# A change to a kernel

A Trainium2 kernel in raw Bass. Each change is traced through the code before it is run; then its result is given, and at the end why.

## The inputs

From the reference program:

~~~python
D_MODEL = 2048
BATCH = 1
SEQ = 512
DEPTH = 1
HEAD_DIM = 64
N_HEADS_A = 16
N_HEADS_B = 16
N_KV_B = 2
REP_B = N_HEADS_B // N_KV_B
D_A = N_HEADS_A * HEAD_DIM
D_B = N_HEADS_B * HEAD_DIM
D_KV_B = N_KV_B * HEAD_DIM
D_MIX = D_A + D_B
IN_COLS = 3 * D_A + D_B + 2 * D_KV_B
N_ALIBI = N_HEADS_A + N_HEADS_B
DILATED_CFG = ((128, 1), (512, 4), (2048, 16))
SWA_WINDOW = 128
BLK = 128
D_FF = -(-(8 * D_MODEL) // (3 * 256)) * 256
EPS = 1e-6
kernel_name = "hybrid_dilated_swa_sink_alibi"
_drawn_inputs = setup_inputs
def setup_inputs(seed: int = 0) -> dict:
    key = jax.random.key(seed)
    ks = jax.random.split(key, 12)
    f32 = jnp.float32
    x = jax.random.normal(ks[0], (BATCH, SEQ, D_MODEL), f32)
    attn_norm = 1.0 + 0.05 * jax.random.normal(ks[1], (DEPTH, D_MODEL), f32)
    w_in = jax.random.normal(ks[2], (DEPTH, D_MODEL, IN_COLS), f32) * D_MODEL ** -0.5
    sinks = 0.5 * jax.random.normal(ks[3], (DEPTH, N_HEADS_B), f32)
    out_norm_a = 1.0 + 0.05 * jax.random.normal(ks[4], (DEPTH, D_A), f32)
    out_norm_b = 1.0 + 0.05 * jax.random.normal(ks[5], (DEPTH, D_B), f32)
    w_out = jax.random.normal(ks[6], (DEPTH, D_MIX, D_MODEL), f32) * D_MIX ** -0.5
    ffn_norm = 1.0 + 0.05 * jax.random.normal(ks[7], (DEPTH, D_MODEL), f32)
    w_gate = jax.random.normal(ks[8], (DEPTH, D_MODEL, D_FF), f32) * D_MODEL ** -0.5
    w_up = jax.random.normal(ks[9], (DEPTH, D_MODEL, D_FF), f32) * D_MODEL ** -0.5
    w_down = jax.random.normal(ks[10], (DEPTH, D_FF, D_MODEL), f32) * D_FF ** -0.5
    final_norm = 1.0 + 0.05 * jax.random.normal(ks[11], (D_MODEL,), f32)
    return {"x": x, "attn_norm": attn_norm, "w_in": w_in, "sinks": sinks,
            "out_norm_a": out_norm_a, "out_norm_b": out_norm_b, "w_out": w_out,
            "ffn_norm": ffn_norm, "w_gate": w_gate, "w_up": w_up, "w_down": w_down,
            "final_norm": final_norm}
def setup_inputs(seed=0):
    import zlib
    import numpy as np
    out = dict(_drawn_inputs(seed))
    spreads = {}
    factors = {}
    for name, (base, spread) in spreads.items():
        noise = np.random.default_rng([zlib.crc32(name.encode()), seed]).standard_normal(out[name].shape)
        drawn = base * np.exp(spread * noise) if base else spread * noise
        out[name] = __import__('jax').numpy.asarray(drawn.astype(out[name].dtype))
    for name, factor in factors.items():
        out[name] = (out[name] * factor).astype(out[name].dtype)
    return out
~~~

## The kernel

This version passes the check below. Parts that the changes do not touch are left out, as marked.

~~~python
import numpy as np
import concourse.bass as bass
from concourse import mybir
from concourse.alu_op_type import AluOpType as ALU
ACT = mybir.ActivationFunctionType
AX_X = mybir.AxisListType.X
F32 = mybir.dt.float32
F32R = mybir.dt.float32r
BYTES = 4
P = 128
SEQ = 512
D = 2048
DH = 64
HEADS = 16
# ... lines 15 to 19 left out
NT = SEQ // P
KD = D // P
NC = D // SEQ
PAIRS = HEADS // 2
# ... lines 24 to 33 left out
U_OUT = U_PAIR + PAIR_U * (PAIRS - 1)
U_DOWN = U_OUT + 64
TILES = FF // P
# ... lines 37 to 44 left out
DOUBLES = KD // 4
QUAD = 7
HALF = SEQ // 2
RING_T = 3
ALL_T = DOUBLES * TILES
FIRST = [(0, 0), (0, 1), (0, 2), (1, 0), (1, 1), (1, 2), (0, 3), (1, 3)]
MIX_PLACE = (1, 3, 2, 0)
LOOP_G = 6
BANK_Q, BANK_K, BANK_QB = 6, 4, 1
BANK_S = (2, 3)
BANK_PT, BANK_O = 5, 7
BANK_SQ = (5, 2)
BANK_G = (0, 4, 6, 1)
BANK_X = (2, 3, 5, 7)
BANK_SET = (BANK_G, BANK_X)
X_PARTS = ((0, 1), (1, 2), (2, 3), (3, 4), (4, 5), (5, 6), (6, 8), (8, 10), (10, 12), (12, 14), (14, 16))
X_ORDER = ("x0", "w0", "x1", "x2", "x3", "w1", "x4", "x5", "w2", "x6", "w3", "x7", "x8", "w4", "x9", "w5", "x10", "w6", "w7")
HEAD_START = (("h", 0), ("w", 0), ("h", 1), ("h", 2), ("h", 3), ("w", 1), ("h", 4), ("h", 5), ("w", 2), ("h", 6), ("h", 7),
              ("w", 3), ("h", 8), ("h", 9), ("w", 4), ("h", 10), ("h", 11), ("w", 5), ("h", 12), ("h", 13), ("w", 6), ("h", 14),
              ("h", 15), ("w", 7), ("f", 0), ("f", 1), ("f", 2), ("s", 0), ("s", 1))
CB_KB, CB_VB = 3 * PAIRS, 3 * PAIRS + 1
BANK_KB, BANK_VB = 2, 3
V1, V5, V6, V7, V3, V2, V4 = range(7)
V_UNITS = 28
# ... lines 69 to 75 stand in the diff
LAST_BANK = (0, 4, 6, 1, 2, 3, 5, 7)
FAST = 7
FAST_U = 2 * FAST
FAST_SUMS = 8
FAST_FROM = "xxyzyxz"
FAST_BANK = ((0, 4), (6, 1))
P5, P6, P7, P3, P1, P4, P2 = range(FAST)
SLOTS = (("S", 0), ("S", 1), ("P", 0), ("S", 2), ("P", 1), ("S", 3), ("P", 2), ("S", 4), ("P", 3), ("S", 5),
         ("P", 4), ("S", 6), ("P", 5), ("S", 7), ("P", 6), ("S", 8), ("P", 7), ("S", 9), ("S", 10), ("P", 8),
         ("S", 11), ("P", 9), ("S", 12), ("P", 10), ("S", 13), ("P", 11), ("P", 12), ("P", 13), ("P", 14), ("P", 15))
PRODUCTS = [(1, 6, 0, 0), (4, 0, 0, 1), (0, 4, 1, 0), (6, 3, 1, 1), (2, 5, 2, 0), (3, 1, 2, 1), (5, 2, 3, 0)]
BOTH, CROSS, OTHER, SPREAD = 0, 1, 2, 3
SEVEN = [(0, 4, 4), (6, 3, 5), (5, 2, 6), (2, 5, 1), (3, 1, 2), (1, 6, 0), (4, 0, 3)]
SEVEN_BANK = (0, 4, 6, 1, 2, 3, 5)
WIDE_ORDER = ((("both", 0, QUAD), ("low", 0, QUAD)), (("low", 0, QUAD), ("both", 0, QUAD)),
              (("both", 0, QUAD), ("low", 0, QUAD)), (("low", 0, 4), ("both", 0, QUAD), ("low", 4, QUAD)))
POSTS = 5
BANK_R2 = 7
SPREAD_T = 25
S_A = [(3, 2, 0, 0, 512, 768), (2, 3, 0, 0, 384, 384), (0, 3, 384, 0, 128, 0), (1, 2, 0, 0, 256, 128)]
S_B = [(0, 2, 0, 0, 128, 0), (1, 2, 128, 0, 256, 128), (2, 3, 0, 128, 256, 384), (3, 3, 256, 256, 256, 640)]
E_A = {b: (e, k0) for b, _, _, k0, _, e in S_A}
E_B = {b: (e, k0) for b, _, _, k0, _, e in S_B}
PT_A = [[(0, (0, 1, 2, 3), 0)], [(1, (1, 2, 3), 0), (3, (3,), 384)], [(2, (2, 3), 0)]]
# ... lines 100 to 106 stand in the diff
        size = int(np.prod(shape[1:])) * BYTES
        t = nc.alloc_sbuf_tensor_at(name, shape, dt, offset=place)
        if at is None:
            spot[0] = place + (size + 31) // 32 * 32
        assert place + size <= nc.sbuf_usable_end, name
        ends[name] = place + size
        return t
# ... lines 114 to 120 stand in the diff
    half = sb("half", [P, 8])
    tick = sb("tick", [P, 20])
    sums = sb("sums", [P, NT, NC])
    total = sb("total", [P, NT])
    mean = sb("mean", [P, 8])
    ssq = sb("ssq", [P, 8])
    inv = sb("inv", [P, 8])
    neg_gain = sb("neg_gain", [P, KD])
    r2_sign = sb("r2_sign", [P, NT])
    place_w = spot[0]
    spot[0] += 1024
    raw = sb("raw", [P, RING, UNIT])
    w_hi = sb("w_hi", [P, RING, UNIT], F32R)
    w_lo = sb("w_lo", [P, RING, UNIT], F32R)
    place_x = spot[0]
# ... lines 136 to 141 stand in the diff
    act_hi = sb("act_hi", [P, 4, SEQ], F32R)
    act_lo = sb("act_lo", [P, 4, SEQ], F32R)
# ... lines 144 to 149 stand in the diff
    k_both = {"A": [sb(f"kA_both{h}", [P, SEQ], F32R) for h in range(2)], "B": [sb("kB_both", [P, SEQ], F32R)] * 2}
    k_lo = {g: [sb(f"k{g}_lo{h}", [P, SEQ], F32R) for h in range(2)] for g in "AB"}
    v_both = {g: sb(f"v{g}_both", [P, NT, 4, DH], F32R) for g in "AB"}
    o_low = sb("o_low", [P, SEQ])
    dist = sb("dist", [P, SEQ])
    lnm = sb("lnm", [P, SEQ])
    band = sb("band", [P, 2 * P], at=place_w)
    bias = sb("bias", [P, SEQ])
    probs = [sb(f"probs{i}", [P, 10 * P]) for i in range(2)]
    pt_hi = sb("pt_hi", [P, 2, SEQ], F32R)
    pt_lo = sb("pt_lo", [P, 2, SEQ], F32R)
    squares = sb("squares", [P, SEQ])
    sq_sum = {"A": sb("sq_a", [P, SEQ]), "B": sb("sq_b", [P, SEQ])}
    r_bc = sb("r_bc", [P, SEQ])
    low = sb("low", [P, 16])
    place_z, place_b = place_g + 4096, ends["bias"]
    x_row = [sb(f"x_row{t}", [P, D], at=at) for t, at in enumerate((place_z, place_b + 12288) * 2)]
    v_x = [sb(f"v_x{u}", [P, 2, SEQ], at=place_b + 4096 * u) for u in range(4)]
    v_y = [sb(f"v_y{u}", [P, 2, SEQ], at=at) for u, at in enumerate((ends["qB_both1"], ends["kB_both"], ends["proj1"]))]
    v_z = [sb(f"v_z{u}", [P, 2, SEQ], at=at) for u, at in enumerate((place_z + 8192, ends["qA_both1"], place_z, place_z + 4096))]
    vf_hi = [sb(f"vf_hi{q}", [P, SEQ], F32R, at=ends["kA_lo1"] + 2048 * q) for q in range(4)]
    vf_lo = [sb(f"vf_lo{q}", [P, SEQ], F32R, at=at)
# ... lines 172 to 192 left out
    s_two = [sb(f"s_two{j}", [P, QUAD, 2, HALF], F32R, at=places_s[j]) for j in range(KD // 2)]
    s_hi = [s_two[j][:, :, 0, :] for j in range(KD // 2)]
    s_lo = [s_two[j][:, :, 1, :] for j in range(KD // 2)]
# ... lines 196 to 230 left out
    x_loaded = [sem(f"x_loaded{i}") for i in range(len(X_PARTS))]
    row_loaded = [sem(f"row_loaded{t}") for t in range(NT)]
    x_moved = [sem(f"x_moved{n}") for n in range(NC)]
    consts_loaded, ident_loaded, ones_done, gains_loaded = sem("consts_loaded"), sem("ident_loaded"), sem("ones_done"), sem("gains_loaded")
    xt_ready, xt_hi_done, xt_lo_done = sem("xt_ready"), sem("xt_hi_done"), sem("xt_lo_done")
# ... lines 236 to 250 left out
    s_ready, bias_done, low_done, sunk = sem("s_ready"), sem("bias_done"), sem("low_done"), sem("sunk")
    exp_done, sink_done, den_done, inv_den_done = sem("exp_done"), sem("sink_done"), sem("den_done"), sem("inv_den_done")
    p_ready, pt_ready, pt_hi_done, pt_lo_done = sem("p_ready"), sem("pt_ready"), sem("pt_hi_done"), sem("pt_lo_done")
    pv_done, o_low_done, o_sq_done, o_taken, sq_added = sem("pv_done"), sem("o_low_done"), sem("o_sq_done"), sem("o_taken"), sem("sq_added")
    ssq_ready, ssq_summed, act_hi_done, act_lo_done = sem("ssq_ready"), sem("ssq_summed"), sem("act_hi_done"), sem("act_lo_done")
    grp_ready, grp_taken, y_done = sem("grp_ready"), sem("grp_taken"), sem("y_done")
    gs_done, silu_done, act_done = sem("gs_done"), sem("silu_done"), sem("act_done")
    s_raw_done, s_sum_done, s_hi_done, s_lo_done = sem("s_raw_done"), sem("s_sum_done"), sem("s_hi_done"), sem("s_lo_done")
    t_loaded = [sem(f"t_loaded{r}") for r in range(RING_T)]
    t_sum_done, t_hi_done, t_lo_done, t_used = sem("t_sum_done"), sem("t_hi_done"), sem("t_lo_done"), sem("t_used")
    prod_ready, bank_taken, folded, post_done = sem("prod_ready"), sem("bank_taken"), sem("folded"), sem("post_done")
    gu_stored = sem("gu_stored")
    gu_loaded = [sem(f"gu_loaded{k}") for k in range(CHUNK)]
    tables_loaded = sem("tables_loaded")
    neg_gain_done, sign_done = sem("neg_gain_done"), sem("sign_done")
    neg_done, gfin_loaded = sem("neg_done"), sem("gfin_loaded")
    scaled, stored = sem("scaled"), sem("stored")
    raw_x, raw_y, raw_z = ([sem(f"fast_{b}_loaded{u}") for u in range(2)] for b in "xyz")
    f_sum_done, f_hi_done, f_lo_done, f_used = sem("f_sum_done"), sem("f_hi_done"), sem("f_lo_done"), sem("f_used")
    a_sum_done, a_hi_done, a_lo_done = sem("a_sum_done"), sem("a_hi_done"), sem("a_lo_done")
    kept, seeded, joined = sem("kept"), sem("seeded"), sem("joined")
    last_ready, gained, scaled_act = sem("last_ready"), sem("gained"), sem("scaled_act")
# ... lines 273 to 279 stand in the diff
        return {"q": 0, "k": PAIRS, "qb": 2 * PAIRS}[kind] + p
    def u_pair(p):
        return U_FIRST if p == 0 else U_PAIR + PAIR_U * (p - 1)
    def v_sum_count(j):
        return j - 3 if j < 16 else j - 11
    def v_first(u):
        return (v_y[0], v_y[1], v_y[2], v_z[1])[u], (raw_vy[0], raw_vy[1], raw_vy[2], raw_vz[1])[u]
    def v_second(u):
        return v_y[u % 3], raw_vy[u % 3], 16 * (2 + u // 3)
    def z_count(u, b):
        return 16 * (b + (u == 1))
    def v_source(j):
        p, u = j // 4, j % 4
        if p == V1:
            return v_first(u)[0]
        if p == V7:
            return v_second(u)[0]
        return v_z[u] if p in (V3, V2) else v_x[u]
    def x_part_of(far, half, u):
        return x_first[:, 8 * far + 2 * u:8 * far + 2 * u + 2, HALF * half:HALF * half + HALF]
    def v_kept5(tp):
        return x_first[:, 2 * tp:2 * tp + 2, 0:HALF]
# ... lines 302 to 304 left out
    def kv_of(a):
        return a // (PAIRS // 2)
# ... lines 307 to 353 left out
    def place_of(i, j):
        return FIRST[j] if isinstance(i, int) and i == 0 and j < 8 else (LOOP_G * i + j // DOUBLES, j % DOUBLES)
    def used_by(i, gj):
        return (7, 8)[gj] if isinstance(i, int) and i == 0 and gj < 2 else 4 * (LOOP_G * i + gj) + 4
    def taken_by(i, gj):
        g = LOOP_G * i + gj
        return 4 * (g + 1) if isinstance(g, int) and g < 2 else 14 * g - 6
    def half_banks(gj, which):
        return bank[BANK_SET[gj % 2][which]][:, :].rearrange("p (a c) -> p a c", c=HALF)
    def double_loads(r, g, d):
        four = t_raw[r][:, :, :, :].rearrange("p a q c -> p (a q c)")
        for i, at in ((0, 0), (1, 7 * HALF)):
            yield (four[:, at:at + SEQ], w_gu[bass.ds(g, 1), d, i, :, :].rearrange("o p c -> (o p) c"))
    @block.sync
    def _(sp):
        def load(u4, s, src, first=False):
            if not first:
                sp.wait_ge(w_lo_done, 4 * u4 - 3 + s)
            sp.dma_start(raw[:, s, :], src).then_inc(raw_loaded[s], 16)
        def tall(cb, j):
            return w_in[bass.ds(cb, 1), j, :, :].rearrange("o p c -> (o p) c")
        for what in X_ORDER:
# ... lines 376 to 381 stand in the diff
                load(m // 4, m % 4, tall((CB_KB, CB_VB)[m % 2], m // 2), first=m < 4)
        def load_unit_in(unit):
            p = 0 if unit < U_PAIR else 1 + (unit - U_PAIR) // PAIR_U
            c, j = (unit - u_pair(p)) // 4, unit % 4
            load(unit // 4, j, tall(col_in(("q", "k", "qb")[c], p), j))
        def load_v(dst, loaded, rows, n, u):
            row = 1024 * (rows - 1) + 256 * u
            sp.dma_start(dst[:, :, :], w_v[row:row + 256, 512 * (n - 1):512 * n].rearrange("(k p) c -> p k c", p=P)).then_inc(loaded, 16)
        def load_row(t):
            if t >= 2:
                sp.wait_ge(sq_done, t - 1)
            sp.dma_start(x_row[t][:, :], x2[P * t:P * (t + 1), :]).then_inc(row_loaded[t], 16)
        load_v(v_y[0], raw_vy[0], 1, 1, 0)
        load_v(v_y[1], raw_vy[1], 1, 1, 1)
        load_unit_in(8)
        load_v(v_y[2], raw_vy[2], 1, 1, 2)
        load_v(v_z[1], raw_vz[1], 1, 1, 3)
        load_v(v_x[0], raw_vx[0], 1, 2, 0)
        load_row(0)
        load_unit_in(9)
        load_v(v_x[1], raw_vx[1], 1, 2, 1)
        load_row(1)
# ... lines 404 to 454 left out
        def load_gu(i, k):
            src = gu_mid[8 * i + k, :, :]
# ... lines 457 to 483 left out
        for s in range(4, 32):
# ... lines 485 to 488 left out
            if s in (8, 11, 18, 25):
                n = (8, 11, 18, 25).index(s)
                sp.wait_ge(x_moved[n], X_SPILLED)
                sp.dma_start(x_res[:, :, 512 * n:512 * (n + 1)],
                             x_mid[:, 512 * n:512 * (n + 1)].rearrange("(t p) c -> p t c", p=P)).then_inc(x_moved[n], 16)
# ... lines 494 to 503 left out
        for c in range(1, CHUNKS):
            for e in range(len(SLOTS)):
# ... lines 506 to 521 left out
                if c == CHUNKS - 1:
                    continue
# ... lines 524 to 548 left out
    def _(pe):
# ... lines 550 to 572 left out
        def first_unit(m):
            j = m // 2
            pe.wait_ge(w_lo_done, m + 1)
            for k in range(4):
# ... lines 577 to 579 left out
                mm = three(bank[(BANK_KB, BANK_VB)[m % 2]][:, :], w_hi[:, m % 4, ws], w_lo[:, m % 4, ws],
                           h_hi[:, 4 * j + k, :], h_lo[:, 4 * j + k, :], j == 0 and k == 0, j == 3 and k == 3)
            mm.then_inc(w_used, 1)
        def v_unit(j):
# ... lines 584 to 590 left out
            for i in range(2):
                q = (2 * j + i) % 4
                pe.wait_ge(vf_lo_done, 2 * j + i + 1)
                for tp in range(2):
                    if V5 <= p <= V3:
                        ah, al = vx_hi[j % 2][:, i, P * tp:P * (tp + 1)], vx_lo[j % 2][:, i, P * tp:P * (tp + 1)]
                    else:
                        k, t = 2 * u + i + (0 if p == V1 else 8), tp + (2 if p == V4 else 0)
                        ah, al = h_hi[:, k, P * t:P * (t + 1)], h_lo[:, k, P * t:P * (t + 1)]
# ... lines 600 to 607 left out
        def out_unit(g, s):
            n, k = s // 4, s % 4
            if g == 1 and n == 1 and k == 0:
                pe.wait_ge(o_taken, 4 * PAIRS)
# ... lines 612 to 615 left out
            for t in range(NT):
# ... lines 617 to 620 left out
                elif k == 0 and g == 0:
                    pe.wait_ge(acc_taken, 3 * PAIRS + {BANK_Q: 0, BANK_K: 1, BANK_QB: 2}.get(BANK_G[t], 0))
# ... lines 623 to 640 left out
        def double(j):
            r, (gj, d) = j % RING_T, place_of(0, j)
            pe.wait_ge(t_lo_done, j + 1)
            for banks in ((BOTH, OTHER), (CROSS, SPREAD)) if (gj, d) == (1, 0) else (range(NT),):
                if (gj, d) == (1, 0):
                    pe.wait_ge(s_raw_done, 35 if banks[0] == BOTH else 40)
                for q in range(2):
                    sh, sl = s_hi[2 * d + q], s_lo[2 * d + q]
                    for ti, si, which, h in PRODUCTS:
                        if which not in banks:
                            continue
# ... lines 652 to 834 left out
        def early():
            for e, (kind, j) in enumerate(EARLY):
                if kind == "S":
                    v_unit(j)
                else:
                    if j == 8:
                        pe.wait_ge(vb_all_done, 1)
                    tall_unit(U_FIRST // 4 + j // 4, j % 4, (BANK_Q0, BANK_K0, BANK_QB0)[j // 4], h_hi, h_lo)
# ... lines 843 to 850 left out
        def pair(p):
            for c, b in enumerate((BANK_Q, BANK_K, BANK_QB)):
# ... lines 853 to 858 left out
                for j in range(4):
                    tall_unit(u_pair(p) // 4 + c, j, b, h_hi, h_lo)
                    attend_both(4 * c + j, p - 1)
        pe.wait_ge(ones_done, 1)
        for _ in range(WARM):
# ... lines 864 to 867 left out
        for p in range(1, PAIRS):
            pair(p)
        for g in range(2):
            for s in range(16):
                out_unit(g, s)
                if g == 0:
                    attend_both(s, PAIRS - 1)
                if g == 1 and s == 2:
                    pe.wait_ge(sq_added, 2 * PAIRS)
                    pe.wait_ge(pt_lo_done, ROUNDS * PAIRS)
# ... lines 878 to 908 left out
        for m, (t, n) in enumerate(LAST):
            if m % 2 and m < 8:
                continue
# ... lines 912 to 916 left out
                    pe.wait_ge(act_lo_done, 16 + CHUNK * CHUNKS + k + 1)
                for mi, ti in todo:
                    if k == 0 and mi < 8:
                        if mi < 4:
                            pe.wait_ge(kept, FAST_U * (CHUNKS - 1))
                        else:
                            pe.wait_ge(grp_taken, TAKEN_DOWN)
                    elif k == 0:
                        pe.wait_ge(grp_taken, TAKEN_DOWN + mi - 7)
                    b, ts = bank[LAST_BANK[mi % 8]], slice(P * ti, P * (ti + 1))
                    wh, wl = last_weights(n, k)
                    mm = three(b[:, :], down_hi[:, k, ts], down_lo[:, k, ts], wh, wl, k == 0, k == 3)
                    if k == 3:
                        mm.then_inc(last_ready, 1)
    @block.scalar
    def _(act):
        def split(u4, s, wait_slot=True):
            act.wait_ge(raw_loaded[s], 16 * (u4 + 1))
            if wait_slot:
                act.wait_ge(w_used, 4 * u4 + s - 3)
            nc.scalar.activation(w_hi[:, s, :], raw[:, s, :], ACT.Copy).then_inc(w_hi_done, 1)
# ... lines 938 to 944 stand in the diff
                    act.wait_ge(sq_done, before + 4 * n + t)
                nc.scalar.activation(out_ap, src[:, t, :], ACT.Square,
                                     accum_out=sums[:, t, n:n + 1]).then_inc(sq_done, 1)
        def q_high(kind, src, count, done):
            act.wait_ge(acc_taken, count)
            for h in range(2):
                own = slice(DH * h, DH * (h + 1))
                nc.scalar.activation(q_both[kind][h][own, :], src[own, :], ACT.Copy).then_inc(done, 1)
        def k_high(count, swap):
            act.wait_ge(acc_taken, count)
            for h in range(2):
                own, to = slice(DH * h, DH * (h + 1)), 1 - h if swap else h
                nc.scalar.activation(k_both["A"][h][DH * to:DH * (to + 1), :], proj[1][own, :],
                                     ACT.Copy).then_inc(ka_hi_done, 1)
        def exps(a, h, blocks, i0):
            kind = HEAD[h][0]
            if i0 == 0 and not (a == 0 and h < 2):
                act.wait_ge(pt_ready, ROUNDS * a + (-2, 0, 3, 6)[h])
            for i, (b, bk, c0, _, keys, e) in enumerate(blocks):
                if kind == "A":
                    act.wait_ge(low_done, 16 * a + 4 * h + i0 + with_bank(blocks, i))
# ... lines 966 to 968 left out
                nc.scalar.activation(probs[h % 2][:, e:e + keys], bank[bk][:, c0:c0 + keys], ACT.Exp,
                                     bias=low[:, col], scale=-1.0, accum_out=den[:, col]).then_inc(exp_done, 1)
            if kind == "B":
                nc.scalar.activation(sink_exp[:, 4 * h - 8:4 * h - 4], low[:, 4 * h:4 * h + 4], ACT.Exp,
                                     bias=sink[:, bass.ds(2 * a + h - 2, 1)], scale=1.0).then_inc(sink_done, 1)
# ... lines 974 to 987 left out
        def o_square(a, j):
# ... lines 989 to 991 left out
            nc.scalar.activation(squares[:, :], o_t[:, bass.ds(PAIRS * j + a, 1), :].rearrange("p o c -> p (o c)"),
# ... lines 993 to 1079 left out
        def v_seed(p):
# ... lines 1081 to 1088 left out
            for tp in range(2):
                src = {V6: v_kept1[:, tp, :], V7: bank[V_BANK[V6][tp]][:, :], V2: v_kept1[:, tp, :], V4: bank[V_BANK[V7][tp]][:, :]}[p]
                nc.scalar.activation(bank[V_BANK[p][tp]][:, :], src, ACT.Copy, scale=-1.0 if p == V4 else 1.0).then_inc(v_moved, 1)
        def v_take(p, n, half):
# ... lines 1093 to 1097 left out
            for tp in range(2):
                t = tp + 2 * half
                nc.scalar.activation(o_t[:, 4 * n:4 * n + 4, P * t:P * (t + 1)], bank[V_BANK[p][tp]][:, :].rearrange("p (a c) -> p a c", c=P),
                                     ACT.Copy, scale=(neg_inv if p == V4 else inv)[:, t:t + 1]).then_inc(v_taken, 1)
        def pair(p):
            a = p - 1
            for s in range(PAIR_U):
                split(*ahead_of(u_pair(p) + s))
                attend_both(s, a)
                if p == 1 and s == 0:
                    v_take(V4, 0, 1)
                    act.wait_ge(vf_lo_done, 2 * V_UNITS)
                    kb_high(0)
                if p == 1 and s == 3:
                    vb_high(0)
                if s == 2:
                    q_high("B", proj[1], 3 * p + 2, qb_hi_done)
                if s == 5:
                    act.wait_ge(s_ready, 16 * a + 8)
                    q_high("A", proj[0], 3 * p + 3, qa_hi_done)
                if s in (9, 10):
                    k_high(3 * p + 4, s == 10)
                if a == 4 and s == 0:
                    kb_high(1)
# ... lines 1122 to 1127 stand in the diff
                    act_high(0, 0)
                if p == PAIRS - 1 and s == 6:
                    act_high(0, 1)
                    act_high(0, 2)
                if p == PAIRS - 1 and s == 8:
                    act_high(0, 3)
        def square_row(t):
            act.wait_ge(row_loaded[t], 16)
            nc.scalar.activation(x_row[t][:, :], x_row[t][:, :], ACT.Square, accum_out=sums[:, t, 0:1]).then_inc(sq_done, 1)
        def raw_copy(dst, b, used):
            act.wait_ge(w_used, used)
            nc.scalar.activation(dst[:, :], bank[b][:, :], ACT.Copy).then_inc(v_moved, 1)
        def early():
            for e, (kind, j) in enumerate(EARLY):
                if kind == "P":
                    split(*ahead_of(U_FIRST + j - 2))
                else:
                    if V5 <= (j + 1) // 4 <= V3:
                        vx_high(j + 1)
                    for h in (2 * j + 3, 2 * j + 4):
                        if h < 2 * V_UNITS:
                            vf_high(h)
# ... lines 1150 to 1169 left out
                if e == 21:
                    v_keep(V5)
                if e == 24:
                    act.wait_ge(vf_lo_done, 30)
                    q_high("A", proj[0], 3, qa_hi_done)
                if e == 29:
                    v_take(V5, 1, 1)
                if e == 30:
                    v_seed(V2)
                if e == 32:
                    v_take(V3, 1, 0)
                if e == 33:
                    v_seed(V4)
                if e in (34, 35):
                    k_high(4, e == 35)
                if e == 36:
                    v_take(V2, 0, 0)
        def act_high(g, k):
            act.wait_ge(o_taken, (14, 30, 16, 32)[g])
            if g == 3:
                act.wait_ge(ssq_ready, 2)
# ... lines 1191 to 1200 stand in the diff
            elif what == "f":
                vf_high(m)
            elif what == "h":
                x_high(m)
        act.wait_ge(tables_loaded, 1)
        early()
        act.wait_ge(consts_loaded, 16 * 5)
        for p in range(1, PAIRS):
            pair(p)
        def s_high(j):
            act.wait_ge(s_sum_done, 3 * (j + 1))
            nc.scalar.activation(s_hi[j], s_raws[j == 5][:, 2:9, :], ACT.Copy).then_inc(s_hi_done, 1)
        def s_gained(j):
            n, q = j // 2, j % 2
            k = 4 * n + q
            act.wait_ge(xt_ready, k + 3)
            if j == 5:
                act.wait_ge(x_moved[0], X_SPILLED)
                act.wait_ge(x_moved[2], X_SPILLED)
                act.wait_ge(sq_done, FIRST_SQ + 12)
            elif j > 0:
                act.wait_ge(s_lo_done, j)
            g0, g1 = (gains[:, G_FFN + i:G_FFN + i + 1] for i in (k, k + 2))
            top, low = mix_bank(n, q), mix_bank(n, q + 2)
            for slot, b, half, g in ((8, top, 0, g0), (7, top, 1, g0), (1, low, 0, g1), (0, low, 1, g1),
                                     (2, low, 1, neg_gain[:, k + 2:k + 3])):
                nc.scalar.activation(s_raws[j == 5][:, slot, :], b[:, HALF * half:HALF * (half + 1)], ACT.Copy, scale=g).then_inc(s_raw_done, 1)
        def spill_mix(n):
            act.wait_ge(grp_taken, 4 * (G_MIX + n) + 4)
            act.dma_start(x_mid[:, 512 * n:512 * (n + 1)].rearrange("(t p) c -> p t c", p=P), x_mix[n][:, :, :]).then_inc(x_moved[n], 16)
# ... lines 1231 to 1270 left out
        for g in range(2):
            for s in range(16):
                split(*ahead(U_OUT // 4 + 4 * g + s // 4, s % 4))
                if g == 0:
                    attend_both(s, PAIRS - 1)
# ... lines 1276 to 1278 left out
                    if s == 2:
                        q_high("B", proj[1], 3 * PAIRS + 2, qb_hi_done)
# ... lines 1281 to 1284 left out
                if g == 1 and s == 0:
                    o_lower(PAIRS - 1, 3)
                    o_square(PAIRS - 1, 1)
# ... lines 1288 to 1291 left out
        for n in range(NC):
            for k in range(8):
# ... lines 1294 to 1299 left out
                if n == 0:
                    continue
# ... lines 1302 to 1421 left out
        def down(c):
            next_tiles = CHUNK if c < CHUNKS - 1 else 4
            for e in range(len(SLOTS)):
# ... lines 1425 to 1446 left out
                if c == CHUNKS - 1 and e == 20:
                    act.wait_ge(f_used, fast_count(c, 2 * P3 + 1))
                    act.dma_start(g_fin[:, :], final_norm.partition_broadcast(P)).then_inc(gfin_loaded, 16)
# ... lines 1450 to 1472 left out
        split(U_LAST // 4, AHEAD)
        done = 0
        act.wait_ge(f_lo_done, FAST_U * (CHUNKS - 1))
        act.wait_ge(act_lo_done, 16 + CHUNK * CHUNKS)
        for j in range(4, 16):
            act.wait_ge(raw_loaded[j % 4], 16 * (U_LAST // 4 + j // 4 + 1))
            nc.scalar.activation(last_hi[:, j - 4, :], raw[:, j % 4, :], ACT.Copy).then_inc(w_hi_done, 1)
            if j in (9, 13):
                squares_of(done, 2)
                done += 2
        squares_of(done, 16 - done)
        act.wait_ge(inv_done, 7)
        act.wait_ge(gained, NC)
        nc.scalar.activation(x_res[:, NT - 1, D // 2:D], o_fin[:, 2:4, :].rearrange("p a c -> p (a c)"), ACT.Copy,
                             scale=inv[:, NT - 1:NT]).then_inc(scaled_act, 1)
        act.wait_ge(scaled_act, 1)
        act.dma_start(out2[P * (NT - 1):SEQ, D // 2:D], x_res[:, NT - 1, D // 2:D]).then_inc(stored, 16)
    @block.vector
    def _(dve):
        def split(u4, s):
            dve.wait_ge(w_hi_done, 4 * u4 + s + 1)
# ... lines 1494 to 1500 stand in the diff
            nc.vector.tensor_tensor(dst, src, hi.bitcast(F32), ALU.subtract).then_inc(done, 1)
        def q_low(kind, src, q, count, done):
            dve.wait_ge(q, count)
            for h in range(2):
                own, other = slice(DH * h, DH * (h + 1)), slice(DH * (1 - h), DH * (2 - h))
                b = q_both[kind][h]
                nc.vector.tensor_tensor(b[other, :], src[own, :], b[own, :].bitcast(F32), ALU.subtract).then_inc(done, 1)
        def row_means(count):
            dve.wait_ge(sq_done, FIRST_SQ + 16 * (count - 1))
            nc.vector.tensor_reduce(total[:, :], sums[:, :, 0:1 if count == 1 else NC], AX_X, ALU.add).then_inc(total_done, 1)
            dve.wait_ge(total_done, count)
            nc.vector.tensor_scalar(mean[:, 0:NT], total[:, :], 1.0 / D, EPS, ALU.mult, ALU.add).then_inc(mean_done, 1)
        def widen_r(wide, scale):
            for t in range(NT):
                ins = nc.vector.tensor_scalar(wide[:, t, :], ones[:, :], scale[:, t:t + 1], None, ALU.mult)
            ins.then_inc(wide_done, 1)
        def take(dst, b, factor, used):
            dve.wait_ge(w_used, used)
            nc.vector.scalar_tensor_tensor(dst, bank[b][:, :], factor, r_bc[:, :], ALU.mult, ALU.mult).then_inc(acc_taken, 1)
        def scale_raw(dst, factor, moved):
            dve.wait_ge(v_moved, moved)
# ... lines 1522 to 1557 left out
        def take_o(a, h):
# ... lines 1559 to 1561 left out
            nc.vector.tensor_tensor(o_t[own, bass.ds(PAIRS * (h // 2) + a, 1), :].rearrange("p o c -> p (o c)"),
# ... lines 1563 to 1628 left out
        def pair(p):
            u, a = u_pair(p), p - 1
            for s in range(PAIR_U):
# ... lines 1632 to 1654 left out
                if p == PAIRS - 1 and s == 5:
                    act_low(0, 0)
                if p == PAIRS - 1 and s == 8:
                    act_low(0, 1)
                if p == PAIRS - 1 and s == 11:
# ... lines 1660 to 1701 left out
        def early():
            for e, (kind, j) in enumerate(EARLY):
# ... lines 1704 to 1732 left out
                    scale_raw(proj[1], 1.0, 2)
                if e == 16:
                    scale_raw(kb_all, 1.0, 1)
                if e == 17:
                    scale_raw(proj[0], -0.125, 5)
                if e == 19:
                    dve.wait_ge(vbt_ready, 1)
                    take(proj[1][:, :], BANK_K0, 1.0, U_FIRST + 8)
                if e == 22:
                    v_sum(15)
                    dve.wait_ge(v_moved, 11)
                    v_add(V6, V6)
                if e == 26:
                    q_low("A", proj[0], qa_hi_done, 2, qa_lo_done)
                if e == 28:
                    dve.wait_ge(vf_used, 32)
                    v_add(V7, V5)
                if e == 37:
                    k_lower(0)
                if e == 38:
                    dve.wait_ge(ka_hi_done, 4)
# ... lines 1754 to 1761 stand in the diff
            elif what == "h":
                x_low(m)
            elif what == "f":
                vf_low(m)
            elif what == "s":
                x_sums(4 * V5 + m)
        def act_low(g, k):
            dst, hi = (act_lo, act_hi) if g < 3 else (act2_lo, act2_hi)
            dve.wait_ge(act_hi_done, 4 * g + k + 1)
            nc.vector.scalar_tensor_tensor(dst[:, k, :], o_t[:, 4 * g + k, :],
                                           gains[:, G_OUT + 4 * g + k:G_OUT + 4 * g + k + 1],
                                           hi[:, k, :].bitcast(F32), ALU.mult, ALU.subtract).then_inc(act_lo_done, 1)
        early()
        dve.wait_ge(consts_loaded, 16 * 5)
        nc.vector.tensor_scalar(neg_sink[:, :], sink[:, :], -1.0, None, ALU.mult).then_inc(neg_done, 1)
        dve.wait_ge(neg_done, 1)
        for p in range(1, PAIRS):
            pair(p)
        def add_out(g, n):
            for t in range(NT):
                wait_group(dve, 4 * g + n, t, U_OUT + 16 * g + 4 * n + 3)
# ... lines 1783 to 1837 left out
        for g in range(2):
            for s in range(16):
                if g == 0 and s == 0:
                    dve.wait_ge(ka_hi_done, 4 * PAIRS)
                    dve.wait_ge(ka_lo_done, 2 * PAIRS)
                    take(proj[1][:, :], BANK_QB, -0.125, U_OUT)
                if g == 0:
                    attend_both(s, PAIRS - 1)
                split(*ahead(U_OUT // 4 + 4 * g + s // 4, s % 4))
                if g == 0:
                    if s == 2:
                        q_low("B", proj[1], qb_hi_done, 2 * PAIRS, qb_lo_done)
                if g == 1 and s == 0:
                    take_o(PAIRS - 1, 3)
# ... lines 1852 to 1866 left out
        for n in range(NC):
            for k in range(8):
# ... lines 1869 to 1877 left out
                if n == 0:
                    continue
# ... lines 1880 to 1995 left out
        def add_down(c, n, t):
            cols = slice(512 * n, 512 * (n + 1))
# ... lines 1998 to 2000 left out
            nc.vector.scalar_tensor_tensor(x_res[:, t, cols], mix_bank(n, t)[:, :], r2_sign[:, t:t + 1], x_res[:, t, cols],
# ... lines 2002 to 2031 left out
        def down(c):
            next_tiles = CHUNK if c < CHUNKS - 1 else 4
            for e in range(len(SLOTS)):
# ... lines 2035 to 2064 left out
                if c < CHUNKS - 1:
                    continue
# ... lines 2067 to 2111 left out
        def add_last(m):
            t, n = LAST[m]
            cols = slice(512 * n, 512 * (n + 1))
            dve.wait_ge(last_ready, m + 1)
            nc.vector.scalar_tensor_tensor(x_res[:, t, cols], bank[LAST_BANK[m % 8]][:, :], r2_sign[:, t:t + 1], x_res[:, t, cols],
                                           ALU.mult, ALU.add).then_inc(grp_taken, 1)
            if t == NT - 1:
                dve.wait_ge(grp_taken, TAKEN_DOWN + m + 1)
                nc.vector.tensor_tensor(o_fin[:, n, :], x_res[:, t, cols], g_fin[:, cols], ALU.mult).then_inc(gained, 1)
# ... lines 2121 to 2158 left out
    def _(pool):
        def invert(count, cols):
            pool.wait_ge(mean_done, count)
            nc.gpsimd.tensor_tensor(inv[:, cols], mean[:, cols], half[:, cols], ALU.pow).then_inc(inv_done, 1)
        def scale_rows(a, h):
            pool.wait_ge(inv_den_done, 4 * a + h + 1)
            nc.gpsimd.tensor_tensor(tick[:, 16 + h:17 + h], half[:, 0:1], half[:, 0:1], ALU.add)
            for b, _, _, _, keys, e in (S_A if HEAD[h][0] == "A" else S_B):
                row = probs[h % 2][:, e:e + keys]
                nc.gpsimd.tensor_scalar(row, row, inv_den[:, 4 * h + b:4 * h + b + 1], 1.0, ALU.mult, ALU.mult).then_inc(p_ready, 1)
        def add_squares(a, j):
            s = sq_sum["AB"[j]][:, :]
            pool.wait_ge(o_sq_done, 2 * a + j + 1)
            nc.gpsimd.tensor_tensor(s, s, squares[:, :], ALU.add).then_inc(sq_added, 1)
        def attend(a):
            scale_rows(a, 0)
            if not (isinstance(a, int) and a == 0):
                add_squares(a - 1, 1)
            scale_rows(a, 1)
            scale_rows(a, 2)
            scale_rows(a, 3)
            add_squares(a, 0)
# ... lines 2181 to 2193 stand in the diff
        def zero_rest(kind):
            for h in range(2):
                rest = slice(DH * (1 - h), DH * (2 - h))
                if (kind, h) != ("A", 0):
                    pool.wait_ge(k_rest_zero, 2 * (kind == "B") + h)
                nc.gpsimd.memset(k_lo[kind][h][rest, :].bitcast(F32), 0.0).then_inc(k_rest_zero, 1)
        pool.wait_ge(vx_sum_done, 16)
        pool.wait_ge(vf_lo_done, 32)
        zero_rest("A")
        pool.wait_ge(vf_used, 40)
        for dst, src in ((dist, c_dist), (lnm, c_lnm)):
            nc.gpsimd.dma_start(dst[:, :], src).then_inc(consts_loaded, 16)
        pool.wait_ge(vf_used, 2 * V_UNITS)
        zero_rest("B")
        pool.wait_ge(k_rest_zero, 4)
        for kind in "AB":
            nc.gpsimd.memset(sq_sum[kind][:, :], 0.0).then_inc(zero_done, 1)
        pool.wait_ge(zero_done, 2)
        attend(0)
        with pool.Fori(1, PAIRS) as a:
            attend(a)
        add_squares(PAIRS - 1, 1)
        invert(2, slice(0, 2 * NT))
        def store_gu(g):
            pool.wait_ge(post_done, POSTS * (g + 1))
            z = part_low if g == 1 else part
            nc.gpsimd.dma_start(gu_mid[g, :, :], z[:, 0:4, :].rearrange("p a c -> p (a c)")).then_inc(gu_stored, 16)
        for g in range(TILES):
            store_gu(g)
            if g == 1:
                invert(3, slice(0, NT))
        for t in range(NT):
            invert(4 + t, slice(t, t + 1))
    block.__exit__(None, None, None)
def constants():
    i = np.arange(P)[:, None]
    d = i + (SEQ - P) - np.arange(SEQ)[None, :]
    times = (d >= 0) * ((d <= 128) * 1 + (d % 4 == 0) + (d % 16 == 0))
    dist = np.where(times > 0, d, BIG).astype(np.float32)
    lnm = np.log(np.maximum(times, 1).astype(np.float64)).astype(np.float32)
    e = i + P - np.arange(2 * P)[None, :]
    band = np.where((e >= 0) & (e < WINDOW), e, BIG).astype(np.float32)
    idx = np.arange(2 * HEADS, dtype=np.float64)
    s = np.exp2(-8.0 * (idx + 1.0) / (2 * HEADS)).astype(np.float32)
    slope = np.tile(np.concatenate([s[0::2], s[1::2]])[None, :], (P, 1)).astype(np.float32)
    return {"c_dist": dist, "c_lnm": lnm, "c_band": band, "c_slope": np.ascontiguousarray(slope),
            "c_ident": np.eye(P, dtype=np.float32)}
# ... lines 2241 to 2253 stand in the diff
    from concourse.bass_utils import run_bass_kernel_spmd
    nc = bacc.Bacc("TRN2", target_bir_lowering=False, num_devices=1)
    arrays, args = {}, {}
    given = {name: np.ascontiguousarray(inputs[name]) for name in INPUTS}
    given.update(laid_out(inputs))
    given.update(constants())
    for name, a in given.items():
        arrays[f"in_{name}"] = a
        args[name] = nc.dram_tensor(f"in_{name}", a.shape, mybir.dt.from_np(a.dtype), kind="ExternalInput").ap()
    args["x_mid"] = nc.dram_tensor("x_mid", (SEQ, D), F32, kind="Internal").ap()
    args["gu_mid"] = nc.dram_tensor("gu_mid", (TILES, P, 2 * SEQ), F32, kind="Internal").ap()
    args["out"] = nc.dram_tensor("out_x", (1, SEQ, D), F32, kind="ExternalOutput").ap()
    build(nc, **args)
    r = run_bass_kernel_spmd(nc, [arrays], core_ids=[0])
    return r.results[0]["out_x"]
~~~

## The check

Each version is built for the chip and then run in the instruction-level simulator with its race detector on. The run must end, and the outputs must be finite and agree with the reference within bounds. A version can fail by a data race, a semaphore race, a deadlock, NaN or inf, wrong values, a read of memory that it has not written, or a refusal by the build. The simulator fills memory that was never written with NaN and refuses most reads of bytes that still belong to an earlier tile.

## Change 1, to the kernel above

~~~diff
--- before.py
+++ after.py
@@ -69,7 +69,7 @@
 V_BANK = ((0, 4), (5, 7), (2, 3), (0, 4), (2, 3), (5, 7), (0, 4))
 BANK_Q0, BANK_K0, BANK_QB0, BANK_TURN = 1, 6, 1, 1
 EARLY = tuple(("S", j) for j in range(4)) + sum(((("P", i), ("S", 4 + i)) for i in range(12)), ()) + tuple(("S", j) for j in range(16, 28))
-WARM = 12
+WARM = 10
 FIRST_SQ = NT
 X_LOADED, X_SPILLED, X_BACK = 16, 32, 48
 LAST = [(t, n) for n in range(NC) for t in (0, 1)] + [(t, n) for t in (2, 3) for n in range(NC)]
@@ -100,7 +100,7 @@
 PT_B = [[(0, (0, 1), 0), (1, (1, 2), 256)], [(2, (2, 3), 0), (3, (3,), 256)]]
 ROUNDS = 10
 HEAD = [("A", 0, 0), ("A", 1, 3), ("B", 0, 6), ("B", 1, 8)]
-def build(nc, x, x_turned, gain_cols, w_in, w_v, sinks, w_out, w_gu, w_down, final_norm, c_dist, c_lnm, c_band, c_slope, c_ident, x_mid, gu_mid, out):
+def build(nc, x, x_head, x_turned, gain_cols, w_in, w_v, sinks, w_out, w_gu, w_down, final_norm, c_dist, c_lnm, c_band, c_slope, c_ident, x_mid, gu_mid, out):
     spot = [(nc.sbuf_base + 63) // 64 * 64]
     def sb(name, shape, dt=F32, at=None):
         place = spot[0] if at is None else at
@@ -114,7 +114,7 @@
     ends = {}
     ident = sb("ident", [P, P])
     ones = sb("ones", [P, P])
-    gains = sb("gains", [P, 2 * KD + 2 * PAIRS])
+    gains = sb("gains", [P, KD + 2 * PAIRS])
     sink = sb("sink", [P, HEADS])
     neg_sink = sb("neg_sink", [P, HEADS])
     slope = sb("slope", [P, 2 * HEADS])
@@ -136,6 +136,7 @@
     h_hi = sb("h_hi", [P, KD, SEQ], F32R)
     place_y = spot[0]
     h_lo = sb("h_lo", [P, KD, SEQ], F32R)
+    gain0 = sb("gain0", [P, KD])
     place_o = spot[0]
     o_t = sb("o_t", [P, 2 * PAIRS, SEQ])
     place_g = spot[0]
@@ -144,6 +145,7 @@
     kb_all = sb("kb_all", [P, SEQ], at=place_g)
     vb_all = sb("vb_all", [P, NT, P], at=place_g + 2048)
     x_first = sb("x_first", [P, KD, SEQ], at=place_o)
+    gain0_x0 = sb("gain0_x0", [P, KD + SEQ], at=place_o - KD * BYTES)
     place_att = spot[0]
     proj = [sb(f"proj{i}", [P, SEQ]) for i in range(2)]
     q_both = {g: [sb(f"q{g}_both{h}", [P, SEQ], F32R) for h in range(2)] for g in "AB"}
@@ -273,7 +275,7 @@
     w_out2 = w_out[0]
     w_down2 = w_down[0]
     x2, out2 = x[0], out[0]
-    G_ATTN, G_FFN, G_OUT = 0, KD, 2 * KD
+    G_FFN, G_OUT = 0, KD
     block = nc.Block()
     block.__enter__()
     def col_in(kind, p):
@@ -376,6 +378,9 @@
             m = int(what[1:])
             if what[0] == "x":
                 k0, k1 = X_PARTS[m]
+                if m == 0:
+                    sp.dma_start(gain0_x0[:, :], x_head).then_inc(x_loaded[0], 16)
+                    continue
                 sp.dma_start(x_first[:, k0:k1, :],
                              x_turned[P * k0:P * k1, :].rearrange("(k p) c -> p k c", p=P)).then_inc(x_loaded[m], 16)
             else:
@@ -938,7 +943,7 @@
         def x_high(k):
             act.wait_ge(x_loaded[x_part(k)], 16)
             nc.scalar.activation(h_hi[:, k, :], x_first[:, k, :], ACT.Copy,
-                                 scale=gains[:, G_ATTN + k:G_ATTN + k + 1]).then_inc(xt_hi_done, 1)
+                                 scale=gain0[:, k:k + 1]).then_inc(xt_hi_done, 1)
         def x_square(src, n, out_ap, before):
             for t in range(NT):
                 if before + 4 * n + t > 0:
@@ -1122,6 +1127,7 @@
                 if a == 4 and s == 8:
                     vb_high(1)
                 if p == PAIRS - 1 and s == 3:
+                    act.wait_ge(gains_loaded, 16)
                     act.wait_ge(kb_lo_done, 4)
                     act.wait_ge(vb_lo_done, 4)
                     act.wait_ge(neg_gain_done, 1)
@@ -1191,10 +1197,8 @@
             dst = act_hi if g < 3 else act2_hi
             nc.scalar.activation(dst[:, k, :], o_t[:, 4 * g + k, :], ACT.Copy,
                                  scale=gains[:, G_OUT + 4 * g + k:G_OUT + 4 * g + k + 1]).then_inc(act_hi_done, 1)
-        act.dma_start(gains[:, :], gain_cols).then_inc(gains_loaded, 16)
         act.wait_ge(ones_done, 2)
         nc.scalar.activation(tick[:, 0:8], half[:, :], ACT.Copy, scale=half[:, 0:1]).then_inc(tables_loaded, 1)
-        act.wait_ge(gains_loaded, 16)
         for what, m in HEAD_START:
             if what == "w":
                 split(m // 4, m % 4, wait_slot=m >= 4)
@@ -1494,7 +1498,7 @@
             nc.vector.tensor_tensor(w_lo[:, s, :], raw[:, s, :], w_hi[:, s, :].bitcast(F32), ALU.subtract).then_inc(w_lo_done, 1)
         def x_low(k):
             dve.wait_ge(xt_hi_done, k + 1)
-            nc.vector.scalar_tensor_tensor(h_lo[:, k, :], x_first[:, k, :], gains[:, G_ATTN + k:G_ATTN + k + 1],
+            nc.vector.scalar_tensor_tensor(h_lo[:, k, :], x_first[:, k, :], gain0[:, k:k + 1],
                                            h_hi[:, k, :].bitcast(F32), ALU.mult, ALU.subtract).then_inc(xt_lo_done, 1)
         def low_half(dst, src, hi, q, count, done):
             dve.wait_ge(q, count)
@@ -1754,8 +1758,8 @@
                     dve.wait_ge(ka_lo_done, 2)
                     take(proj[1][:, :], BANK_QB0, -0.125, U_FIRST + 12)
                 if e == 39:
+                    dve.wait_ge(gains_loaded, 16)
                     nc.vector.tensor_scalar(neg_gain[:, :], gains[:, G_FFN:G_FFN + KD], -1.0, None, ALU.mult).then_inc(neg_gain_done, 1)
-        dve.wait_ge(gains_loaded, 16)
         for what, m in HEAD_START:
             if what == "w":
                 split(m // 4, m % 4)
@@ -2181,13 +2185,13 @@
         nc.gpsimd.memset(ones[:, :], 1.0).then_inc(ones_done, 1)
         nc.gpsimd.memset(half[:, :], -0.5).then_inc(ones_done, 1)
         pool.wait_ge(ones_done, 2)
-        pool.wait_ge(gains_loaded, 16)
         for u in range(4):
             for k in (2 * u, 2 * u + 1, 2 * u + 8, 2 * u + 9):
                 pool.wait_ge(xt_lo_done, max(k, 2 * u + 9) + 1)
-                nc.gpsimd.tensor_scalar(x_first[:, k, :], x_first[:, k, :], gains[:, G_ATTN + k:G_ATTN + k + 1], 1.0,
+                nc.gpsimd.tensor_scalar(x_first[:, k, :], x_first[:, k, :], gain0[:, k:k + 1], 1.0,
                                         ALU.mult, ALU.mult).then_inc(x_gained, 1)
         nc.gpsimd.dma_start(ident[:, :], c_ident).then_inc(ident_loaded, 16)
+        nc.gpsimd.dma_start(gains[:, :], gain_cols).then_inc(gains_loaded, 16)
         for dst, src in ((band, c_band), (slope, c_slope), (sink, sinks[0, :].partition_broadcast(P))):
             nc.gpsimd.dma_start(dst[:, :], src).then_inc(consts_loaded, 16)
         invert(1, slice(0, NT))
@@ -2241,13 +2245,15 @@
 INPUTS = ["x", "sinks", "w_out", "w_down", "final_norm"]
 def laid_out(inputs):
     x, w_in = np.asarray(inputs["x"]), np.asarray(inputs["w_in"])
-    cols = [np.asarray(inputs[name])[0].reshape(-1, P).T for name in ("attn_norm", "ffn_norm", "out_norm_a", "out_norm_b")]
+    cols = [np.asarray(inputs[name])[0].reshape(-1, P).T for name in ("ffn_norm", "out_norm_a", "out_norm_b")]
+    gain0 = np.asarray(inputs["attn_norm"])[0].reshape(-1, P).T
+    x_head = np.concatenate([gain0, x[0].T[:P]], axis=1)
     w_v = w_in[0][:, 2 * D_A:3 * D_A]
     w_in = np.concatenate([w_in[0][:, :2 * D_A], w_in[0][:, 3 * D_A:]], axis=1)
     w_in = w_in.reshape(4, 4, P, IN_COLS // P, P).transpose(3, 0, 2, 1, 4).reshape(IN_COLS // P, 4, P, 4 * P)
     w_gu = np.stack([np.asarray(inputs[name])[0].reshape(DOUBLES, 4, P, TILES, P) for name in ("w_gate", "w_up")])
     w_gu = w_gu.transpose(4, 1, 0, 3, 2, 5).reshape(TILES, DOUBLES, 2, P, 4 * P)
-    return {"w_gu": np.ascontiguousarray(w_gu), "x_turned": np.ascontiguousarray(x[0].T), "gain_cols": np.ascontiguousarray(np.concatenate(cols, axis=1)),
+    return {"w_gu": np.ascontiguousarray(w_gu), "x_head": np.ascontiguousarray(x_head), "x_turned": np.ascontiguousarray(x[0].T), "gain_cols": np.ascontiguousarray(np.concatenate(cols, axis=1)),
             "w_in": np.ascontiguousarray(w_in), "w_v": np.ascontiguousarray(w_v)}
 def kernel(**inputs):
     import concourse.bacc as bacc
~~~

### Trace

1. The hunks, in order.
- `WARM` goes from 12 to 10: trips of a TensorE loop.
- `build` takes a new DRAM input `x_head`.
- `gains` shrinks from 48 to 32 columns.
- New tensor `gain0` [P, 16] between `h_lo` and `place_o`.
- New tensor `gain0_x0` [P, 528] at `place_o - 64`.
- `G_ATTN` goes; `G_FFN, G_OUT = 0, 16`.
- SP: part `x0` becomes one DMA into `gain0_x0`, incrementing `x_loaded[0]`.
- ScalarE `x_high` takes its scale from `gain0`.
- ScalarE `pair(7)`, s == 3: new wait on `gains_loaded`.
- ScalarE loses the DMA of `gains` and its early wait.
- VectorE `x_low` reads `gain0`.
- VectorE's wait on `gains_loaded` moves to e == 39 of `early`.
- GpSimd loses its wait on `gains_loaded`, reads `gain0`, and issues the DMA of `gains` after `ident`.
- Host: builds `x_head` and a shorter `gain_cols`.

2. Addresses. `gain0` takes 16 × 4 = 64 bytes, a multiple of 32, so `spot` advances by exactly 64 and `gain0` starts at `place_o - 64`. `gain0_x0` starts at the same byte and spans 528 × 4 = 2112 bytes. Its columns 0 to 15 are `gain0`. Its columns 16 to 527 cover `place_o` to `place_o + 2048`, which is `x_first[:, 0, :]`. `gains` falls from 192 to 128 bytes, so `place_w` through `place_y` move down by 64, and `gain0` restores `place_o` and everything after it to the old addresses. The total is unchanged. Does an alias placed from `place_x` or `place_y` now reach into `gain0`? `h_hi` and `h_lo` keep their sizes, and printed places such as `place_z` and `place_b` hang on addresses after `place_o`. The definition of `places_s` is left out.

3. Contents. `attn_norm[0].reshape(-1, P).T` is [128, 16], with column k holding the gains of features 128k to 128k+127, as the old first block of `cols` did. `x[0].T[:P]` is [128, 512], the same rows as `x_turned[0:128]` that `X_PARTS[0] = (0, 1)` loaded. The concatenation is [128, 528] float32, matching `gain0_x0[:, :]`; a plain copy issued from SP with no cast is legal. `cols` now has 16 + 8 + 8 = 32 columns, equal to `KD + 2 * PAIRS`. `G_FFN + k` covers columns 0 to 15, and `G_OUT + 4 * g + k` runs from 16 (g 0, k 0) to 31 (g 3, k 3), the last column.

4. Who writes the bytes under the names that are read? No instruction names `gain0` as a destination, and `x_first[:, 0, :]` is no longer a named destination of a DMA. Both are written as `gain0_x0`. Is this a read of unwritten memory? The bytes are physically written by the DMA before the reads of steps 5 to 7. All three tensors are placed with `alloc_sbuf_tensor_at` and stay live for the whole program; no tile is released and handed on. Step 2 shows each read range inside the 2112 written bytes. Whether the simulator tracks ownership by name for such tensors is not stated in the Trainium skill. The printed lines give written bytes at every address read, so this remains a residual risk and not a traced fault.

5. ScalarE reads. `x_high(k)` waits `x_loaded[x_part(k)] >= 16`. `HEAD_START` begins with `("h", 0)`, whose part is 0, so the first wait is `x_loaded[0] >= 16`. The Trainium skill, "DMA: Bandwidth & Descriptors", states that only the full 16 means all data has landed; one DMA increments this semaphore, once, by 16, so the wait has a single meaning. For k = 1, 7 and 15 the wait names another part (1, 6, 10), not the `x0` transfer. The cover comes from the earlier wait: `x_high(0)` precedes them in ScalarE's stream, and the Trainium skill, "PSUM — Partial Sum Buffer", gives ScalarE, VectorE and GpSimd strict FIFO queues, so none starts before that wait has passed. The scale is a float32 [P, 1] SBUF pointer, legal for an activation.

6. VectorE reads. `x_low(k)` waits `xt_hi_done >= k + 1`, raised on completion of `x_high(k)`. At k = 0 that chains to `x_loaded[0]`; at k = 15 it needs 16. `x_sums` may read `x_first` too; its body is left out, and it comes at the end of `HEAD_START`, behind all sixteen `x_low` waits.

7. GpSimd reads. The wait is `xt_lo_done >= 2u + 10`: 10, 12, 14, 16 for u = 0 to 3. Each implies `x_low(0)` finished, hence the DMA landed. The in-place write of `x_first[:, 0, :]` follows both the DMA and its ScalarE and VectorE readers by the same wait. The removed `pool.wait_ge(gains_loaded, 16)` guarded only the gain operand; the printed GpSimd code has no other read of `gains`.

8. Late readers of `gains`. On ScalarE, `act_high` and `s_gained` read it. The first printed `act_high(0, 0)` sits at p == 7, s == 3, directly under the new wait; the rest, and `s_gained`, come later. On VectorE, `neg_gain` is built at e == 39 right after the moved wait. `EARLY` has 4 + 24 + 12 = 40 entries, so e == 39 is reached. `act_low(0, 0)` in `pair(7)` follows it. Reads in left-out lines cannot be checked. `gains_loaded` still has one increment of 16.

9. Can the moved DMA close a cycle? GpSimd issues it after `ones_done >= 2` and `xt_lo_done >= 16` only. `ones_done` comes from GpSimd's own memsets, and `xt_lo_done` depends on the `HEAD_START` loops, which no longer wait on `gains_loaded`. VectorE's wait at e == 39 therefore has a producer that needs nothing from `early`. `invert(1, ...)` is delayed by one issue and gains no wait. The neighbouring DMAs write `ident`, `band`, `slope` and `sink` on other semaphores. `band` sits at `place_w`, which moved together with its reserved 1024 bytes, well past `gains`.

10. ScalarE's removed block carried only the DMA and the `gains_loaded` wait; `ones_done >= 2` and `tables_loaded` stay.

11. `WARM`. The loop body is left out, so no semaphore count tied to it is visible. The first real unit is held by `pe.wait_ge(w_lo_done, m + 1)` and starts its group with `j == 0 and k == 0`, independent of the number of earlier trips.

12. Weighing. Addresses, shapes and column indices agree, every printed read of `gain0` and `gains` has an ordering chain, and no wait cycle appears. The riskiest new access is the read of `gain0[:, k:k + 1]` and `x_first[:, 0, :]`, loaded only through `gain0_x0`. It is closed in place by `at=place_o - KD * BYTES` and in time by `act.wait_ge(x_loaded[x_part(k)], 16)` at k = 0. A refusal of the aliased read is the likeliest failure, and an unseen overlap second. The version is expected to pass.

Verdict before the run: it passes the check (chance of passing: 82 in 100).

### Result

The version read memory that it had not written, or went out of bounds.

~~~text
RuntimeError: Attempt to read data for sbuf tensor x_first_75 (id: 32) accessed memory that's potentially conflicting with
  - gain0_x0_76 (line 108, 
~~~

## Trying a fix

The refused read names `x_first_75`; the conflicting tensor is `gain0_x0_76`, and line 108 belongs to that tensor's entry, after which the message is cut. The change made SP write `gain0_x0[:, :]`: 16 gain columns, then 512 columns that are `x_first[:, 0, :]`. `x_high(0)` then reads those bytes as `x_first`, likely the refused read. The wait on `x_loaded[0]` orders the bytes but does not change the tensor they were written under, which step 4 left as a residual risk. The scale `gain0[:, 0:1]` has the same slip, as do the reads in `x_low` and on GpSimd. Writer and readers need one tensor. Renaming only the readers could miss left-out ones; widening `x_first` by 16 columns and cutting both views from it keeps the single DMA.

~~~diff
--- before.py
+++ after.py
@@ -137,5 +137,5 @@
     place_y = spot[0]
     h_lo = sb("h_lo", [P, KD, SEQ], F32R)
-    gain0 = sb("gain0", [P, KD])
+    spot[0] += KD * BYTES
     place_o = spot[0]
     o_t = sb("o_t", [P, 2 * PAIRS, SEQ])
@@ -145,6 +145,7 @@
     kb_all = sb("kb_all", [P, SEQ], at=place_g)
     vb_all = sb("vb_all", [P, NT, P], at=place_g + 2048)
-    x_first = sb("x_first", [P, KD, SEQ], at=place_o)
-    gain0_x0 = sb("gain0_x0", [P, KD + SEQ], at=place_o - KD * BYTES)
+    gain_x = sb("x_first", [P, KD + KD * SEQ], at=place_o - KD * BYTES)
+    gain0 = gain_x[:, 0:KD]
+    x_first = gain_x[:, KD:KD + KD * SEQ].rearrange("p (k c) -> p k c", c=SEQ)
     place_att = spot[0]
     proj = [sb(f"proj{i}", [P, SEQ]) for i in range(2)]
@@ -380,5 +381,5 @@
                 k0, k1 = X_PARTS[m]
                 if m == 0:
-                    sp.dma_start(gain0_x0[:, :], x_head).then_inc(x_loaded[0], 16)
+                    sp.dma_start(gain_x[:, 0:KD + SEQ], x_head).then_inc(x_loaded[0], 16)
                     continue
                 sp.dma_start(x_first[:, k0:k1, :],
~~~

The DMA and every reader of `gain0` and `x_first` now use one tensor, so the conflict goes. The reserved 64 bytes keep `place_o`, and `ends["x_first"]` is unchanged: 64 + 32768 bytes from `place_o - 64`. No semaphore count moves. The risks are a left-out line that needs `x_first` to be a tensor and not a view, and a later fault that the early refusal hid, such as a left-out reader of `gains`. Slices of such views are already printed, so a pass is likely. Chance of passing: 82 in 100.

The patched version passed the check.

The run confirms that one tensor under both views ends the refusal; the version was not run on a chip. The patch only quiets the check: addresses, bytes, waits and the single DMA stay the same. It gives up nothing of the change. The slip on `gain0` was not tested apart from `x_first`, and that `x_high(0)` is the refused read stays an inference. The fear for left-out uses of a view did not come true.

## Why change 1 failed

The deciding rule comes from the check and the message: bytes last written through one tensor still belong to it, and most reads through another, this one among them, are refused. In the passing kernel `sp.dma_start(x_first[:, k0:k1, :], ...)` wrote part 0 under the name that is read; the new `continue` skips it. Only the checker objects: the addresses coincide, and `x_loaded[0]` at 16 means all data has landed, as step 5 found.

The trace in hindsight. Step 4 reached the place and let it go. It noted "Both are written as `gain0_x0`", then concluded "this remains a residual risk and not a traced fault". It took physically written bytes as enough for tensors that are placed by hand and never released. The check's description says that the simulator refuses most reads of bytes still belonging to an earlier tile, and the printed code shows `x_high(0)` reading `x_first[:, 0, :]` with no write under that name before it. That happens on every schedule. Step 12 then called the access "closed in place by `at=place_o - KD * BYTES`"; that line makes the addresses coincide, which is true, but it is also what lays a second tensor over the bytes, so it does not close the access for the check. The patched version keeps that address and passes because the names became views of one tensor. The arithmetic of steps 2 and 3 (64, 2112, 32 columns) and the 40 entries of step 8 hold on recount.

To carry over. When a change merges two loads into one DMA through a new tensor placed over existing ones, check that every range read afterwards was last written through the tensor it is read through, or a view of it. Matching addresses and a sound wait do not satisfy the simulator's ownership check.
